# A change to a kernel

A Trainium2 kernel in raw Bass. Each change is traced through the code before it is run; then its result is given, and at the end why.

## The inputs

From the reference program:

~~~python
D_MODEL = 1024
BATCH = 1
SEQ = 256
DEPTH = 2
N_HEADS = 16
HEAD_DIM = D_MODEL // N_HEADS
CONV_WIDTH = 31
D_FF = ((8 * D_MODEL // 3) + 127) // 128 * 128
N_EXPERTS = 8
TOP_K = 2
Q_BLOCK = 128
EPS = 1e-6
N_A_LAYERS = (DEPTH + 1) // 2
N_B_LAYERS = DEPTH - N_A_LAYERS
N_DENSE = (DEPTH + 1) // 2
N_MOE = DEPTH // 2
FORGET_BIAS_MEAN = 2.0
DEPTH_2 = 1
HEAD_DIM_2 = 64
MIX_WIDTH = D_MODEL
ATT_HEADS = 8
GDN_HEADS = 8
ATT_WIDTH = ATT_HEADS * HEAD_DIM_2
GDN_WIDTH = GDN_HEADS * HEAD_DIM_2
MOBA_BLOCK = 256
MOBA_TOPK = 3
MOBA_QCHUNK = 32
GDN_CHUNK = 64
CONV_WIDTH_2 = 4
D_FF_2 = 4 * D_MODEL
REL_BUCKETS = 32
REL_MAX_EXACT = 16
REL_MAX_DIST = 128
IN_SIZES = [ATT_WIDTH, ATT_WIDTH, ATT_WIDTH, 3 * GDN_WIDTH, GDN_WIDTH, GDN_HEADS, GDN_HEADS]
IN_COLS = sum(IN_SIZES)
_drawn_inputs = setup_inputs
def setup_inputs(seed=0):
    out = dict(first_inputs(seed))
    for name, value in second_inputs(seed + 1).items():
        if name != "x":
            out[name + "_2"] = value
    return out
def setup_inputs(seed=0):
    import zlib
    import numpy as np
    out = dict(_drawn_inputs(seed))
    spreads = {}
    factors = {}
    for name, (base, spread) in spreads.items():
        noise = np.random.default_rng([zlib.crc32(name.encode()), seed]).standard_normal(out[name].shape)
        drawn = base * np.exp(spread * noise) if base else spread * noise
        out[name] = __import__('jax').numpy.asarray(drawn.astype(out[name].dtype))
    for name, factor in factors.items():
        out[name] = (out[name] * factor).astype(out[name].dtype)
    return out
~~~

## The kernel

This version passes the check below. Parts that the changes do not touch are left out, as marked.

~~~python
from contextlib import ExitStack
import numpy as np
import concourse.bass as bass
from concourse import mybir
F32 = mybir.dt.float32
I32 = mybir.dt.int32
F32R = mybir.dt.float32r
ALU = mybir.AluOpType
ACT = mybir.ActivationFunctionType
AX = mybir.AxisListType.X
P = 128
D = 1024
SEQ = 256
TT = SEQ // P
DC = D // P
EPS = 1e-6
NEG = -1e30
HEADS = 16
DH = 64
TAPS = 31
FF = 2816
FT = FF // P
EXPERTS = 8
ATT2 = 512
GH = 8
# ... lines 26 to 29 left out
BUCKETS = 32
LEVELS = 6
# ... lines 32 to 36 left out
N_WIN, N_WOUT, N_FFN, N_Q, N_KV, N_O = 4, 2, 17, 2, 4, 2
NATIVE = N_WIN + N_WOUT
N_PRE = NATIVE + N_FFN + N_Q + N_KV + N_O
PER_EXPERT = 17
RAW = 3
# ... lines 42 to 45 left out
FREE = RING
# ... lines 47 to 56 stand in the diff
N_CONST = TOKENS + TT
VEC = {}
N_VEC = 0
# ... lines 60 to 62 left out
    VEC[_name] = N_VEC
    N_VEC += _n
WF, WAB, WR = 0, DC * HEADS, DC * (HEADS + 2 * GH)
N_NARROW = DC * (HEADS + EXPERTS + 2 * GH)
R_RB, R_ALOG, R_DT, R_NORM = 0, 8, 16, 24
N_ROW = 24 + DH
def shape_constants():
# ... lines 70 to 72 left out
    tables = {
# ... lines 74 to 96 left out
    bias = np.zeros((BUCKETS, 2 * HK), np.float32)
# ... lines 98 to 104 left out
        self.full, self.free, self.uses, self.at, self.next = full, free, [0] * 8, {}, 0
    def add(self, name):
        b = self.next
        self.at[name] = (b, self.uses[b])
        self.uses[b] += 1
        self.next = (b + 1) % 8
    def add_at(self, name, b):
        self.at[name] = (b, self.uses[b])
        self.uses[b] += 1
# ... lines 114 to 120 left out
def build(nc, dr, out, dbg=None):
    with ExitStack() as ctx:
        def sb(name, cols, dt=F32):
            return ctx.enter_context(nc.sbuf_tensor(name, [P, cols], dt))
        sems = {}
        def S(name):
            if name not in sems:
                sems[name] = ctx.enter_context(nc.semaphore(name))
            return sems[name]
# ... lines 130 to 141 left out
        big, big_r = sb2("big", 8192)
        f1, f1_r = sb2("f1", 2048)
        f2, f2_r = sb2("f2", 2048)
        f3, f3_r = sb2("f3", 2048)
        g1 = sb("g1", 2048)
        gb = sb("gb", 2 * D)
        cst = sb("cst", N_CONST)
        vec = sb("vec", N_VEC)
        nar = sb("nar", N_NARROW)
        row = sb("row", N_ROW)
        ss = sb("ss", 16)
        mid, mid_r = sb2("mid", 512)
# ... lines 154 to 156 left out
        ps = [ctx.enter_context(nc.psum_tensor(f"ps{b}", [P, 512], F32)) for b in range(8)]
        X = x_t[:, :].rearrange("p (t d) -> p t d", t=TT)
        H = h_t[:, :].rearrange("p (t d) -> p t d", t=TT)
        HT = ht_t[:, :].rearrange("p (c s) -> p c s", c=DC)
# ... lines 161 to 167 left out
        pre = Banks([S(f"full{b}") for b in range(8)], [S(f"free{b}") for b in range(8)])
        post = Banks(pre.full, pre.free)
# ... lines 170 to 189 left out
        for i in range(DC):
            pre.add(("gate", i))
# ... lines 192 to 203 stand in the diff
        plan_norm(pre, 2)
# ... lines 205 to 212 left out
        plan_norm(pre, 3)
# ... lines 214 to 220 stand in the diff
        for tt in range(TT):
# ... lines 222 to 229 left out
        for tt in range(TT):
            for j in range(3):
                post.add(("tm", tt, j))
        for tt in range(TT):
            post.add(("v2", tt))
        plan_attention(post, 1, GH)
        for tt in range(TT):
# ... lines 237 to 239 left out
        for tt in range(TT):
# ... lines 241 to 243 left out
        for n, tt in (("C0", 0), ("QK", 0), ("QK", 1), ("C0", 1)):
# ... lines 245 to 255 left out
        for tt in range(TT):
# ... lines 257 to 262 left out
        for tt in range(TT):
# ... lines 264 to 272 left out
        for tt in range(TT):
# ... lines 274 to 280 stand in the diff
        def opened(pe, B, name):
            b, k = B.at[name]
            if k:
                pe.wait_ge(B.free[b], k)
            return ps[b]
        def closed(B, name, ins):
            ins.then_inc(B.full[B.at[name][0]], 1)
        def filled(eng, B, name):
            b, k = B.at[name]
            eng.wait_ge(B.full[b], k + 1)
            return ps[b]
        def let_go(B, name, ins):
            b, k = B.at[name]
            ins.then_inc(B.free[b], 1)
            return B.free[b], k + 1
# ... lines 296 to 308 left out
        ATH = big_r[:, 0:1024].rearrange("p (b f s) -> p b f s", b=2, f=2)
        ATL = big_r[:, 1024:2048].rearrange("p (b f s) -> p b f s", b=2, f=2)
# ... lines 311 to 318 left out
        UPAD = SEQ + TAPS - 1
        U = big[:, 0:DC * UPAD].rearrange("p (c s) -> p c s", c=DC)
# ... lines 321 to 325 left out
        DIAG = ([f1[:, t * P:(t + 1) * P] for t in range(16)] + [h_t[:, t * P:(t + 1) * P] for t in range(16)]
                + [big[:, 8192 - (t + 1) * P:8192 - t * P] for t in range(30)]
# ... lines 328 to 341 stand in the diff
        HTGL = f1_r[:, 1024:2048].rearrange("p (c s) -> p c s", s=P)
# ... lines 343 to 351 left out
        ATEH = f2_r[:, 0:1024].rearrange("p (b n) -> p b n", b=2)
# ... lines 353 to 409 left out
        def pre_unit(h):
# ... lines 411 to 417 stand in the diff
        block = ctx.enter_context(nc.Block())
        def half_of(t, k):
            return t[:, k * HALF:(k + 1) * HALF]
        def ring_half(h):
            k = h % RING
# ... lines 423 to 439 stand in the diff
                if n >= RAW + NATIVE:
                    sp.wait_ge(S("p_split"), pre_last_half(n - RAW) + 1)
                elif n >= RAW:
                    sp.wait_ge(S("used"), n - RAW + 1)
# ... lines 444 to 523 left out
            ch(nc.gpsimd.tensor_copy(SLOT_OF[:, 4:8], block))
# ... lines 525 to 534 stand in the diff
                if n == EXPERTS:
# ... lines 536 to 543 stand in the diff
            for tt in range(TT):
                pool.wait_ge(S("h_ready"), 7 + tt)
# ... lines 546 to 552 stand in the diff
            for n in range(2 * TT):
# ... lines 554 to 556 left out
            pool.dma_start(LIST, dr["list"].rearrange("a p k -> p a k")).then_inc(S("pool_moved"), 16)
# ... lines 558 to 560 left out
                nc.gpsimd.tensor_scalar(PX[:, tt, :], C("iota"), CP[:, tt:tt + 1], None, ALU.is_equal).then_inc(S("last_sel"), 1)
# ... lines 562 to 572 left out
            pool.sem_inc(S("e_turn"), 1)
            for k in range(2):
                for tt in range(TT):
                    pool.indirect_dma_start(X[:, tt, :], None, items, bass.IndirectOffsetOnAxis(ap=SLOT_OF[:, 4 + 2 * k + tt:5 + 2 * k + tt], axis=0),
                                            compute_op=ALU.add).then_inc(S("y_in"), 16)
# ... lines 578 to 600 stand in the diff
                for j in range(4):
                    bank = filled(act, B, ("T", u, j))
                    for gname, pair in gains:
                        for c in range(2 * j, 2 * j + 2):
# ... lines 605 to 610 stand in the diff
                bank = filled(eng, B, ("T", u, j))
                for gname, dst in gains:
# ... lines 613 to 622 left out
                eng.sem_inc(B.free[B.at[("T", u, j)][0]], 1)
        ht_count = {0: 0, 3: 1}
        x_before = {1: 0, 2: 2, 3: 4, 7: 6}
# ... lines 626 to 639 left out
                        dve.sem_inc(B.free[B.at[("T", u, j - 1)][0]], 1)
            dve.wait_ge(S("ht_lo"), n)
            dve.sem_inc(B.free[B.at[("T", u, 3)][0]], 1)
# ... lines 643 to 645 left out
        def norm_dve(dve, ch, B, u, order, gains):
            for tt in range(TT):
                root(dve, ch, tt, order)
                if u == 3:
                    dve.wait_ge(S("ld_gb0"), 32)
                    ins = nc.vector.scalar_tensor_tensor(H[:, tt, :], X[:, tt, :], ss[:, 6 + tt:7 + tt], gb[:, 0:D], ALU.mult, ALU.mult)
                else:
                    ins = nc.vector.tensor_scalar(H[:, tt, :], X[:, tt, :], ss[:, 6 + tt:7 + tt], None, ALU.mult)
                ins.then_inc(S("h_ready"), 1)
# ... lines 655 to 660 stand in the diff
            if owed:
                ins.then_inc(S(owed.pop()), 1)
            return ins
# ... lines 664 to 671 left out
                        ins = nc.tensor.transpose(bank[:, o:o + P], H[:, tt, c * P:(c + 1) * P], C("ident"))
# ... lines 673 to 700 left out
        def high_pre(act, quarter_of=None):
            h = todo["high_pre"] if quarter_of == 0 else count("high_pre")
            n, part = pre_unit(h)
            k = (n - N_PRE) % RAW
            act.wait_ge(S(f"ld_w{k}"), 16 * sum(1 for m in range(n + 1) if (m - N_PRE) % RAW == k))
            if h >= SPLIT:
                act.wait_ge(S("p_used"), h - SPLIT + 1)
            if quarter_of is None:
                nc.scalar.activation(half_of(wh, h % SPLIT), half_of(raw, 2 * k + part), ACT.Copy).then_inc(S("p_high"), 1)
            else:
                nc.scalar.activation(quarter(half_of(wh, h % SPLIT), quarter_of), quarter(half_of(raw, 2 * k + part), quarter_of),
                                     ACT.Copy).then_inc(S("p_high" if quarter_of else "p_quarter"), 1)
        def low_pre(dve, quarter_of=None):
# ... lines 714 to 727 left out
        def high_post(act):
# ... lines 729 to 735 left out
            nc.scalar.activation(half_of(wh, h % SPLIT), half_of(raw, 2 * (n % RAW) + part), ACT.Copy).then_inc(S("b_high"), 1)
        def low_post(dve):
            h = count("low_post")
            n, part = h // 2, h % 2
            dve.wait_ge(S("b_high"), h + 1)
# ... lines 741 to 746 stand in the diff
                    nc.scalar.activation(SGF[:, i % 2, 0:SEQ], bank[:, 0:SEQ], ACT.Silu).then_inc(S("f_silu"), 1)
                    high_pre(act)
# ... lines 749 to 755 stand in the diff
                for i in (2 * s, 2 * s + 1):
                    bank = filled(dve, pre, ("ff", i))
                    dve.wait_ge(S("f_silu"), i + 1)
                    ins = nc.vector.tensor_tensor(PRF[:, i % 2, 0:SEQ], bank[:, SEQ:2 * SEQ], SGF[:, i % 2, 0:SEQ], ALU.mult)
                    let_go(pre, ("ff", i), ins)
                    low_pre(dve)
# ... lines 762 to 768 stand in the diff
        def mlp_act(act):
# ... lines 770 to 791 left out
        def attention_act(act, B, a, heads, base, beside={}):
# ... lines 793 to 836 left out
        def gather_act(act, misc, half, bank=ps[7]):
            act.wait_ge(S("e_misc"), misc)
            nc.scalar.activation(gathered(HTGH, half), bank[:, :], ACT.Copy).then_inc(S("e_hh"), 1)
        def gather_low(dve, n, half, bank=ps[7]):
# ... lines 841 to 843 left out
        def mix_act(act, name):
            for tt in range(TT):
                for c in range(2):
                    bank = filled(act, post, (name, tt, c))
                    at = tt * D + c * 512
                    nc.scalar.activation(ht_t[:, at:at + 512], bank[:, :], ACT.Square, scale=D ** -0.5,
                                         accum_out=ss[:, 8 + 2 * tt + c:9 + 2 * tt + c]).then_inc(S("post_sq"), 1)
                act.wait_ge(S("post_eps"), (name == "mlp") * TT + tt + 1)
                act.wait_ge(S("post_sq"), 2 * TT * (name == "mlp") + 2 * tt + 2)
# ... lines 853 to 864 stand in the diff
# ... lines 865 to 868 left out
            for tt in range(TT):
                bank = filled(act, post, ("z", tt))
                ins = nc.scalar.activation(ZS[:, tt, :], bank[:, :], ACT.Silu)
# ... lines 872 to 878 stand in the diff
            act.wait_ge(S("ab_ready"), 1)
            ch(nc.scalar.activation(BETA, TMP[1], ACT.Exp, scale=-1.0))
# ... lines 881 to 883 left out
            nc.scalar.activation(TMP[3][:, 0, :], row[:, R_ALOG:R_ALOG + GH], ACT.Exp).then_inc(S("ab_exp"), 1)
            nc.scalar.activation(IDR, C("ident"), ACT.Copy).then_inc(S("nar_high"), 1)
            nc.scalar.activation(BDR, C("blockdecay"), ACT.Copy).then_inc(S("nar_high"), 1)
            high_post(act)
            act.wait_ge(S("gc_ready"), 1)
# ... lines 889 to 894 stand in the diff
# ... lines 895 to 925 left out
            for j in range(2):
# ... lines 927 to 932 stand in the diff
                if tt == 0:
                    high_post(act)
                act.wait_ge(S("o_ms"), tt + 1)
                nc.scalar.activation(TMP[1][:, tt, :], TMP[0][:, tt, :], ACT.Sqrt, scale=1.0 / DH,
                                     bias=cst[:, EPSCOL:EPSCOL + 1]).then_inc(S("o_root"), 1)
            high_post(act)
            for tt in range(TT):
                bank = filled(act, post, ("og", tt))
                nc.scalar.activation(MG.hi[:, :, tt], bank[:, :].rearrange("p (c s) -> p c s", s=P), ACT.Copy).then_inc(S("mg_high"), 1)
            high_post(act)
            high_post(act)
# ... lines 944 to 952 stand in the diff
# ... lines 953 to 958 left out
                for n in range(i * per, min((i + 1) * per, len(DIAG))):
                    w = VEC["w_dw"] + TAP_OF[n][1] * DC + TAP_OF[n][0]
                    nc.scalar.activation(DIAG[n], C("ident"), ACT.Copy, scale=vec[:, w:w + 1]).then_inc(S("diag"), 1)
            for i in CONV_PE:
                bank = filled(act, pre, ("cv", i))
                ins = nc.scalar.activation(CV[:, i, :], bank[:, 0:SEQ], ACT.Identity, bias=V("b_dw", i))
# ... lines 965 to 970 stand in the diff
            bank = filled(act, pre, ("var",))
# ... lines 972 to 982 stand in the diff
            norm_act(act, pre, 1, "x_done", 1, [("ffn0", HT1)])
# ... lines 984 to 990 stand in the diff
                high_pre(act)
            for n in range(4):
                high_pre(act)
            nc.scalar.activation(IDA, C("ident"), ACT.Copy).then_inc(S("nar_high"), 1)
            nc.scalar.activation(CAU, C("causal"), ACT.Copy).then_inc(S("nar_high"), 1)
            bank = filled(act, pre, ("f",))
            ins = nc.scalar.activation(FA[0:HEADS, 0, :], bank[0:HEADS, 0:SEQ], ACT.Identity,
                                       bias=V("b_f", 0)[0:HEADS, :])
# ... lines 999 to 1006 left out
            high_pre(act)
            norm_act(act, pre, 3, "x_done", 3, [(None, HT)])
# ... lines 1009 to 1014 stand in the diff
            for h in range(2):
                act.wait_ge(S(f"ld_e{h}"), 16)
                nc.scalar.activation(half_of(wh, h), ring_half(h), ACT.Copy).then_inc(S("high"), 1)
# ... lines 1018 to 1024 stand in the diff
            with act.Fori(0, n_items) as i:
# ... lines 1026 to 1029 left out
                def tile_t(s):
                    w = 512 if s < 5 else 256
                    act.wait_ge(S("e_tr"), i * 6 + (s + 1))
                    nc.scalar.activation(ATEH[:, s % 2, 0:w], ps[6][:, 0:w], ACT.Copy).then_inc(S("e_ath"), 1)
# ... lines 1034 to 1040 stand in the diff
                    item_output(act, i, "e_ysh", c)
# ... lines 1042 to 1087 left out
        def attention_dve(dve, ch, B, a, heads, base, beside=None):
# ... lines 1089 to 1172 left out
                nc.vector.tensor_scalar(PG[:, tt, :], C("iota"), POSI[:, tt, 0:1], None, ALU.is_equal).then_inc(S("e_pg"), 1)
# ... lines 1174 to 1226 left out
        def per_head(a, tt=None):
# ... lines 1228 to 1230 left out
        def delta_dve(dve, ch):
# ... lines 1232 to 1263 left out
            dve.sem_inc(S("glog"), 1)
            for tt in range(TT):
                b, k = post.at[("z", tt)]
# ... lines 1267 to 1273 stand in the diff
                    low_post(dve)
# ... lines 1275 to 1326 left out
        def scan_dve(dve, ch):
# ... lines 1328 to 1452 left out
            low_post(dve)
            low_post(dve)
# ... lines 1455 to 1462 stand in the diff
                bank = filled(dve, pre, ("a", i))
                b, k = pre.at[("gate", i)]
                dve.wait_ge(pre.free[b], k + 1)
# ... lines 1466 to 1500 left out
            glu(6)
# ... lines 1502 to 1507 stand in the diff
            for i in range(DC):
                nc.vector.scalar_tensor_tensor(CV[:, i, :], bank[:, 0:SEQ], -1.0 / D, CV[:, i, :], ALU.mult,
# ... lines 1510 to 1521 left out
            dve.wait_ge(S("gb0_used"), 2)
            add_four(dve, pre, "wout", "x_done", None)
            norm_dve(dve, ch, pre, 1, 1, [("ffn0", HT1)])
            low_pre(dve)
# ... lines 1526 to 1532 stand in the diff
                low_pre(dve)
            ch(nc.vector.memset(FA[0:HEADS, 3, :], 1.0))
# ... lines 1535 to 1632 left out
                                               ALU.mult, ALU.mult).then_inc(S("x_first"), 1)
# ... lines 1634 to 1644 stand in the diff
            scan_dve(dve, ch)
# ... lines 1646 to 1651 left out
        def _(pe):
            ident = C("ident")
# ... lines 1654 to 1660 left out
                return slot(k)
# ... lines 1662 to 1667 stand in the diff
                return half_of(wh, h % SPLIT), half_of(wl, h % SPLIT)
            def half_used(B):
                used("p_used" if B is pre else "b_used")
            def three(bank, xh, xl, h, l, start, stop):
                first = nc.tensor.matmul(bank, xh, h, start=start, stop=False)
# ... lines 1673 to 1676 left out
            def features(B, name, pair, ready=None):
                h, l = (t.rearrange("p (c n) -> p c n", c=DC) for t in half_unit_of(B))
                bank = opened(pe, B, name)
                for i in range(2):
                    o = bank[:, i * SEQ:(i + 1) * SEQ].rearrange("p (t s) -> p t s", t=TT)
                    for c in range(DC):
                        if ready and i == 0:
                            ready(c)
                        first, ins = three(o, h[:, c, i * P:(i + 1) * P], l[:, c, i * P:(i + 1) * P], pair.hi[:, c], pair.lo[:, c],
# ... lines 1686 to 1756 left out
                                ins = nc.tensor.matmul(bank[:, lo:hi], C("anti"), HKBS[h // 4][:, h % 4, SEQ - nk:SEQ],
                                                       start=False, stop=True)
# ... lines 1759 to 1788 left out
            def heads_in_rows(B, name, a, n, done):
                bank = opened(pe, B, name)
                pe.wait_ge(S("att_out"), done + n + 1)
                for c in range(2 * n, 2 * n + 2):
                    for tt in range(TT):
# ... lines 1794 to 1801 stand in the diff
                w = unit().rearrange("p (c n) -> p c n", c=DC)
# ... lines 1803 to 1807 left out
            for i in CONV_PE + (DC - 1,):
# ... lines 1809 to 1812 left out
                for n in mine:
                    t = TAP_OF[n][1]
                    ins = nc.tensor.matmul(bank[:, 0:SEQ], DIAG[n], U[:, i, t:t + SEQ], start=(n == mine[0]), stop=(n == mine[-1]))
# ... lines 1816 to 1821 stand in the diff
                    pe.wait_ge(S("conv_pe"), CONV_PE.index(c) + 1)
                else:
                    pe.wait_ge(S("conv"), CONV_DVE.index(c) + 1)
                ins = nc.tensor.matmul(bank[:, 0:SEQ], C("ones"), CV[:, c, :], start=(c == 0), stop=(c == DC - 1))
            closed(pre, ("mu",), ins)
            bank = opened(pe, pre, ("var",))
            for c in range(DC):
                pe.wait_ge(S("squares"), c + 1)
# ... lines 1830 to 1836 stand in the diff
                if s:
                    pe.wait_ge(S("f_at"), 2 * s)
# ... lines 1839 to 1845 stand in the diff
                features(pre, ("k", n), HTK, (lambda c: lows_ready(2, c, 1, 2)) if n == 0 else None)
# ... lines 1847 to 1849 left out
            for c in range(DC):
                first, ins = three(bank[0:HEADS, 0:SEQ].rearrange("p (t s) -> p t s", t=TT), wfh[:, c, :], wfl[:, c, :],
# ... lines 1852 to 1867 left out
            for c in range(2):
                for k in range(2):
                    if c == 0:
                        for n in (2 * k, 2 * k + 1):
# ... lines 1872 to 1877 stand in the diff
            for tt in range(TT):
                for c in range(DC):
                    if tt == 0:
                        pe.wait_ge(S("ht_dve" if c // 2 % 2 else "ht_act"), 4 * ht_count[3] + c // 4 * 2 + c % 2 + 1)
# ... lines 1882 to 1887 stand in the diff
            e8 = EXPERTS
            nc.tensor.matmul(bank[:, 0:e8], C("before"), RT[:, 0, :], start=True, stop=True)
            nc.tensor.matmul(bank[:, e8:2 * e8], C("ones"), RT[:, 0, :], start=True, stop=False)
            nc.tensor.matmul(bank[:, e8:2 * e8], C("before"), RT[:, 1, :], start=False, stop=True)
            nc.tensor.matmul(bank[:, 2 * e8:3 * e8], C("ones"), RT[:, 0, :], start=True, stop=False)
            ins = nc.tensor.matmul(bank[:, 2 * e8:3 * e8], C("ones"), RT[:, 1, :], start=False, stop=True)
            closed(pre, ("pos",), ins)
            def gather(half, free_from, pg, bank=ps[7]):
# ... lines 1896 to 1898 left out
                for c in range(4 * half, 4 * half + 4):
                    for n, (tt, part) in enumerate(((0, GH_), (1, GH_), (0, GL_), (1, GL_))):
                        ins = nc.tensor.matmul(bank[:, (c % 4) * P:(c % 4 + 1) * P], part[:, tt, c * P:(c + 1) * P], PG[:, tt, :],
                                               start=(n == 0), stop=(n == 3))
# ... lines 1903 to 1914 stand in the diff
            pe.wait_ge(S("routed"), 1)
            n_items = pe.value_load(nit[0:1, 0:1], min_val=EXPERTS, max_val=EXPERTS + 3)
            with pe.Fori(0, n_items) as i:
# ... lines 1918 to 1923 left out
                def product(bank, n):
                    per = HALF // n
                    for part in range(DC // per):
                        h, l = (t.rearrange("p (c n) -> p c n", c=per) for t in half_unit())
                        for c in range(per):
                            k = part * per + c
                            first, ins = three(bank[:, 0:n], HTGH[:, k, :], HTGL[:, k, :], h[:, c, :], l[:, c, :],
# ... lines 1931 to 1988 left out
            for n in range(4):
                pe.wait_ge(S("last_out"), 3 if n % 2 else 2)
                ins = nc.tensor.matmul(ps[n][:, :], PTX[:, (n // 2) * P:(n // 2 + 1) * P], YS[:, (n % 2) * 512:(n % 2 + 1) * 512],
# ... lines 1992 to 2001 stand in the diff
            for k in range(2):
# ... lines 2003 to 2005 left out
            for tt in range(TT):
                for c in range(DC):
                    first, ins = three(bank[:, tt * 16:(tt + 1) * 16], HT1.hi[:, c, tt], HT1.lo[:, c, tt], wabh[:, c, :], wabl[:, c, :],
# ... lines 2009 to 2191 left out
            for tt in range(TT):
                b, k = post.at[("og", tt)]
# ... lines 2194 to 2200 stand in the diff
                    pe.wait_ge(S("f_at"), FT + s)
                    down(post, "mlp", s - 1, FT2 // 2)
            pe.wait_ge(S("f_at"), FT + FT2 // 2)
# ... lines 2204 to 2211 left out
        at = 0
# ... lines 2213 to 2272 left out
    vec = np.zeros((P, N_VEC), np.float32)
# ... lines 2274 to 2284 left out
    narrow = np.concatenate([ktile(w).reshape(P, -1) for w in
                             (inp["w_kvf"][:, 2 * D:], w2[:, 7 * ATT2:], inp["router_w"][0])], axis=1)
    const, bias = shape_constants()
# ... lines 2288 to 2298 left out
def kernel(**inputs):
# ... lines 2300 to 2303 left out
    dr = {k: nc.dram_tensor("in_" + k, a.shape, F32, kind="ExternalInput").ap() for k, a in arrays.items()}
    dr["scratch"] = nc.dram_tensor("scratch", (GH, HK), F32).ap()
    dr["tokens"] = nc.dram_tensor("tokens", (SEQ, D), F32).ap()
    dr["list"] = nc.dram_tensor("list", (EXPERTS + 4, P, 2), F32).ap()
    dr["items"] = nc.dram_tensor("items", (EXPERTS + 4, P, D), F32).ap()
# ... lines 2309 to 2313 left out
~~~

## The check

Each version is built for the chip and then run in the instruction-level simulator with its race detector on. The run must end, and the outputs must be finite and agree with the reference within bounds. A version can fail by a data race, a semaphore race, a deadlock, NaN or inf, wrong values, a read of memory that it has not written, or a refusal by the build. The simulator fills memory that was never written with NaN and refuses most reads of bytes that still belong to an earlier tile.

## Change 1, to the kernel above

~~~diff
--- before.py
+++ after.py
@@ -47,10 +47,11 @@
 FFN_HALVES = FT + FT // 2
 N_POST = 3 + 3 + 1 + 2 + 16
 POST0 = N_PRE + EXPERTS * PER_EXPERT
-CONST_NAMES = ["ident", "anti", "causal", "blockdecay", "before", "ones", "iota", "tri64", "all64"]
+CONST_NAMES = ["anti", "causal", "blockdecay", "before", "ones", "iota", "tri64", "all64"]
 CONST = {n: i * P for i, n in enumerate(CONST_NAMES)}
 LEVEL0 = len(CONST_NAMES) * P
-IOTA8 = LEVEL0 + LEVELS * P
+CONST["ident"] = LEVEL0 + LEVELS * P
+IOTA8 = CONST["ident"] + P
 EPSCOL = IOTA8 + EXPERTS
 TOKENS = EPSCOL + 1
 HK = 384
@@ -192,12 +193,13 @@
             pre.add(("a", i))
         for i in CONV_PE + (DC - 1,):
             pre.add(("cv", i))
+        pre.add(("hk",))
         pre.add(("mu",))
         pre.add(("var",))
         plan_four(pre, "wout")
         plan_norm(pre, 1)
         for i in range(FT):
-            pre.add_at(("ff", i), i % 4)
+            pre.add_at(("ff", i), (i + 1) % 4)
         for tt in range(TT):
             for c in range(2):
                 pre.add_at(("ffd", tt, c), 4 + 2 * tt + c)
@@ -214,7 +216,6 @@
         pre.add(("logits",))
         pre.add(("pos",))
         post.uses = list(pre.uses)
-        post.add(("hk",))
         plan_norm(post, 5)
         for n in range(6):
             post.add(("g", n))
@@ -274,7 +275,7 @@
             post.add(("og", tt))
         plan_norm(post, 7)
         for i in range(FT2 // 2):
-            post.add_at(("up", i), i % 4)
+            post.add_at(("up", i), (i + 3) % 4)
         for tt in range(TT):
             for c in range(2):
                 post.add_at(("mlp", tt, c), 4 + 2 * tt + c)
@@ -328,14 +329,15 @@
                 + [ring[:, 3 * UNIT + t * P:3 * UNIT + (t + 1) * P] for t in range(SHARED)])
         TAP_OF = [(i, t) for i in CONV_PE for t in range(TAPS)] + [(DC - 1, t) for t in range(TAPS - SHARED, TAPS)]
         assert DC * (UPAD + SEQ) + 30 * P <= 8192 and len(DIAG) == len(TAP_OF)
-        QZS = [t.rearrange("p (h s) -> p h s", s=SEQ) for t in (big[:, 0:HEADS * SEQ], g1[:, :])]
-        PRS = [big[:, at:at + 768].rearrange("p (b n) -> p b n", b=2) for at in (4096, 6272)]
-        PTS = [big[:, at:at + 768].rearrange("p (b n) -> p b n", b=2) for at in (4864, 7040)]
-        NL = big[:, 5632:5632 + SEQ]
-        IDA, CAU = big_r[:, 6912:6912 + P], big_r[:, 6912 + P:6912 + 2 * P]
-        NLH, NLL = big_r[:, 7168:7168 + 3 * P], big_r[:, 7168 + 3 * P:7168 + 6 * P]
+        QZS = [t.rearrange("p (h s) -> p h s", s=SEQ) for t in (big[:, 4096:8192], g1[:, :])]
+        HKR = g1[0:GH, 2 * HK:3 * HK]
+        PRS = [big[:, at:at + 768].rearrange("p (b n) -> p b n", b=2) for at in (0, 6272)]
+        PTS = [big[:, at:at + 768].rearrange("p (b n) -> p b n", b=2) for at in (768, 7040)]
+        NL = big[:, 1536:1536 + SEQ]
+        IDA, CAU = big_r[:, 2816:2816 + P], big_r[:, 2816 + P:2816 + 2 * P]
+        NLH, NLL = big_r[:, 3072:3072 + 3 * P], big_r[:, 3072 + 3 * P:3072 + 6 * P]
         SUMS = rt[:, 96:128].rearrange("p (t h) -> p t h", t=TT)
-        FA = big[:, 5888:5888 + 4 * SEQ].rearrange("p (b s) -> p b s", b=4)
+        FA = big[:, 1792:1792 + 4 * SEQ].rearrange("p (b s) -> p b s", b=4)
         KT = f1[:, :].rearrange("p (c s) -> p c s", s=SEQ)
         HKBS = [t[:, 1024:2048].rearrange("p (h s) -> p h s", s=SEQ) for t in (f1, f3)]
         HTGH = f1_r[:, 0:1024].rearrange("p (c s) -> p c s", s=P)
@@ -411,7 +413,7 @@
             if h < FFN_HALVES:
                 return NATIVE + h // 2, h % 2
             return NATIVE + N_FFN + (h - FFN_HALVES) // 2, (h - FFN_HALVES) % 2
-        todo = {"high_pre": 0, "low_pre": 0, "half_pre": 0, "high_post": 2, "low_post": 2, "half_post": 0}
+        todo = {"high_pre": 0, "low_pre": 0, "half_pre": 0, "high_post": 2, "low_post": 2, "half_post": 0, "tables": 0}
         def count(name):
             todo[name] += 1
             return todo[name] - 1
@@ -423,17 +425,24 @@
             return half_of(raw, k) if k < 2 * RAW else (big[:, 4096:6144], f3[:, :], big[:, 0:2048])[k - 2 * RAW]
         @block.sync
         def _(sp):
-            sp.dma_start(X, dr["x"].rearrange("(t p) d -> p t d", p=P)).then_inc(S("ld_x"), 16)
-            sp.dma_start(cst[:, :], dr["const"]).then_inc(S("ld_const"), 16)
+            first = slice(CONST["ident"], N_CONST)
+            sp.dma_start(X[:, 0, :], dr["x"][0:P, :]).then_inc(S("ld_x0"), 16)
+            sp.dma_start(cst[:, first], dr["const"][:, first]).then_inc(S("ld_ident"), 16)
+            sp.dma_start(X[:, 1, :], dr["x"][P:SEQ, :]).then_inc(S("ld_x1"), 16)
             sp.dma_start(vec[:, :], dr["vec"]).then_inc(S("ld_vec"), 16)
-            sp.dma_start(nar[:, :], dr["narrow"]).then_inc(S("ld_narrow"), 16)
-            sp.dma_start(row[:, :], dr["rows"].partition_broadcast(P)).then_inc(S("ld_vec"), 16)
-            sp.dma_start(gb[:, 0:D], dr["gains"][0, :].partition_broadcast(P)).then_inc(S("ld_gb0"), 16)
-            sp.dma_start(gb[:, D:2 * D], dr["gains"][1, :].partition_broadcast(P)).then_inc(S("ld_gb1"), 16)
-            sp.dma_start(g1[0:BUCKETS, 0:2 * HK], dr["bias"]).then_inc(S("ld_narrow"), 16)
+            def later_loads():
+                rest = slice(0, CONST["ident"])
+                sp.dma_start(cst[:, rest], dr["const"][:, rest]).then_inc(S("ld_const"), 16)
+                sp.dma_start(nar[:, :], dr["narrow"]).then_inc(S("ld_narrow"), 16)
+                sp.dma_start(row[:, :], dr["rows"].partition_broadcast(P)).then_inc(S("ld_narrow"), 16)
+                sp.dma_start(gb[:, 0:D], dr["gains"][0, :].partition_broadcast(P)).then_inc(S("ld_gb0"), 16)
+                sp.dma_start(gb[:, D:2 * D], dr["gains"][1, :].partition_broadcast(P)).then_inc(S("ld_gb1"), 16)
+                sp.dma_start(g1[0:BUCKETS, 0:2 * HK], dr["bias"]).then_inc(S("ld_narrow"), 16)
             ws = dr["ws"]
             for n in range(N_PRE):
-                if n == NATIVE:
+                if n == 2:
+                    later_loads()
+                if n == NATIVE + RAW:
                     sp.wait_ge(S("gb0_used"), 2)
                     sp.dma_start(gb[:, 0:D], dr["gains"][4, :].partition_broadcast(P)).then_inc(S("ld_gb0"), 16)
                 k = (n - N_PRE) % RAW
@@ -525,10 +534,6 @@
         @block.gpsimd
         def _(pool):
             nc.gpsimd.memset(U[:, :, 0:TAPS - 1], 0.0).then_inc(S("pad"), 1)
-            pool.wait_ge(S("ld_gb0"), 16)
-            pool.wait_ge(S("h_ready"), 2)
-            for tt in range(TT):
-                nc.gpsimd.tensor_tensor(X[:, tt, :], X[:, tt, :], gb[:, 0:D], ALU.add).then_inc(S("gb0_used"), 1)
             nc.gpsimd.memset(wl[:, 0:D].bitcast(F32), 0.0).then_inc(S("pool_steps"), 1)
             pool.wait_ge(S("pool_steps"), 1)
             for n in range(EXPERTS, EXPERTS + 4):
@@ -536,8 +541,19 @@
                     pool.dma_start(dr["list"].rearrange("a p k -> p a k"), wl[:, 0:2 * (EXPERTS + 4)].bitcast(F32).rearrange(
                         "p (a k) -> p a k", k=2)).then_inc(S("pool_moved"), 16)
                 pool.dma_start(dr["items"][n, :, :], wl[:, 0:D].bitcast(F32)).then_inc(S("pool_moved"), 16)
-            pool.wait_ge(S("x_done"), 4)
-            nc.gpsimd.memset(big[:, 0:HEADS * SEQ], 0.0).then_inc(S("pad"), 1)
+            pool.wait_ge(S("ld_gb0"), 16)
+            pool.wait_ge(S("silu_y"), 8)
+            for tt in range(TT):
+                nc.gpsimd.tensor_tensor(X[:, tt, :], X[:, tt, :], gb[:, 0:D], ALU.add).then_inc(S("gb0_used"), 1)
+            b, k = pre.at[("hk",)]
+            pool.wait_ge(pre.free[b], k + 1)
+            nc.gpsimd.tensor_tensor(HKR, HKR, g1[0:GH, HK:2 * HK], ALU.add).then_inc(S("pool_steps"), 1)
+            pool.wait_ge(S("pool_steps"), 2)
+            pool.dma_start(dr["scratch"], HKR).then_inc(S("hk_out"), 16)
+            pool.wait_ge(S("hk_out"), 16)
+            nc.gpsimd.memset(g1[:, :], 0.0).then_inc(S("pad"), 1)
+            pool.wait_ge(S("f_silu"), 2)
+            nc.gpsimd.memset(QZS[0], 0.0).then_inc(S("pad"), 1)
             pool.wait_ge(S("att_done"), 1)
             nc.gpsimd.memset(PTX, 0.0).then_inc(S("pad"), 1)
             nc.gpsimd.memset(GS, 0.0).then_inc(S("pad"), 1)
@@ -546,7 +562,7 @@
                 pool.dma_start(dr["tokens"][tt * P:(tt + 1) * P, :], H[:, tt, :]).then_inc(S("pool_moved"), 16)
             pool.wait_ge(S("routed"), 1)
             ch = Chain(pool, "pool_steps")
-            ch.n = 1
+            ch.n = 2
             slots_of_tokens(pool, ch)
             lists = dr["list"].rearrange("a p k -> (a p) k")
             items = dr["items"].rearrange("a p n -> (a p) n")
@@ -578,23 +594,24 @@
                 pool.wait_ge(S("y_in"), 16 * TT * (k + 1))
             pool.wait_ge(S("experts_done"), 2)
             nc.gpsimd.memset(GU_[:, :, 0:TAPS2 - 1], 0.0).then_inc(S("pad"), 1)
-            pool.wait_ge(S("hk_ready"), 1)
-            nc.gpsimd.memset(g1[:, :], 0.0).then_inc(S("pad"), 1)
-            pool.dma_start(dr["scratch"], f1[0:GH, 0:HK]).then_inc(S("hk_out"), 16)
-            pool.wait_ge(S("hk_out"), 16)
             for h in range(GH):
                 src = bass.AP(dr["scratch"].tensor, h * HK, [[1, P], [1, SEQ]])
                 pool.dma_start(HKBS[h // 4][:, h % 4, :], src).then_inc(S("hk_in"), 16)
             filled(pool, post, ("ab",))
             nc.gpsimd.memset(GTP, 0.0).then_inc(S("pad"), 1)
+        def table_for(act, function):
+            at = 496 + count("tables")
+            nc.scalar.activation(mid[0:1, at:at + 1], cst[0:1, 0:1], function)
         def norm_act(act, B, u, ready, order, gains):
-            for tt in range(TT):
-                act.wait_ge(S(ready), 16 if u == 0 else x_before.get(u, 0) + tt + 1)
+            if u in (1, 2, 3, 4):
+                table_for(act, ACT.Sqrt)
+            for tt in range(TT):
+                act.wait_ge(S(f"ld_x{tt}" if u == 0 else ready), 16 if u == 0 else x_before.get(u, 0) + tt + 1)
                 nc.scalar.activation(H[:, tt, :], X[:, tt, :], ACT.Square, scale=D ** -0.5,
                                      accum_out=ss[:, tt:tt + 1]).then_inc(S("sumsq"), 1)
                 act.wait_ge(S("sumsq"), 2 * order + tt + 1)
                 if u == 0 and tt == 0:
-                    act.wait_ge(S("ld_const"), 16)
+                    act.wait_ge(S("ld_ident"), 16)
                 nc.scalar.activation(ss[:, 4 + tt:5 + tt], ss[:, tt:tt + 1], ACT.Sqrt,
                                      bias=cst[:, EPSCOL:EPSCOL + 1]).then_inc(S("root"), 1)
             if u in split_base:
@@ -605,6 +622,8 @@
                             src = bank[:, (c % 2) * SEQ:(c % 2 + 1) * SEQ].rearrange("p (t s) -> p t s", t=TT)
                             nc.scalar.activation(pair.hi[:, c], src, ACT.Copy, scale=V(gname, c)).then_inc(S("ht_hi"), 1)
             elif gains:
+                if u == 0:
+                    act.wait_ge(S("ld_vec"), 16)
                 transposed(act, B, u, gains, 0)
         def transposed(eng, B, u, gains, half):
             for j in range(half, 4, 2):
@@ -655,6 +674,8 @@
             if u in split_base:
                 lows_dve(dve, B, u, gains)
             elif gains:
+                if u == 0:
+                    dve.wait_ge(S("ld_vec"), 16)
                 transposed(dve, B, u, gains, 1)
         owed = []
         def pay(ins):
@@ -741,6 +762,7 @@
             nc.vector.tensor_tensor(half_of(wl, h % SPLIT), half_of(raw, 2 * (n % RAW) + part),
                                     half_of(wh, h % SPLIT).bitcast(F32), ALU.subtract).then_inc(S("b_split"), 1)
         def ffn_act(act):
+            table_for(act, ACT.Silu)
             for s in range(FT // 2):
                 for i in (2 * s, 2 * s + 1):
                     bank = filled(act, pre, ("ff", i))
@@ -749,7 +771,7 @@
                     b, k = pre.at[("ff", i)]
                     act.wait_ge(pre.free[b], k + 1)
                     nc.scalar.activation(ATH[:, s % 2, i % 2, :], PRF[:, i % 2, 0:SEQ], ACT.Copy).then_inc(S("f_ath"), 1)
-                if s:
+                if 0 < s < FT // 2 - 1:
                     high_pre(act)
         def ffn_dve(dve):
             for s in range(FT // 2):
@@ -762,7 +784,7 @@
                     dve.wait_ge(S("f_ath"), i + 1)
                     nc.vector.tensor_tensor(ATL[:, s % 2, i % 2, :], PRF[:, i % 2, 0:SEQ], ATH[:, s % 2, i % 2, :].bitcast(F32),
                                             ALU.subtract).then_inc(S("f_at"), 1)
-                if s:
+                if 0 < s < FT // 2 - 1:
                     low_pre(dve)
         def two(a):
             return a.rearrange("p f s -> p (f s)")
@@ -853,12 +875,13 @@
                 nc.scalar.activation(ss[:, 4 + tt:5 + tt], ss[:, 9 + 2 * tt:10 + 2 * tt], ACT.Sqrt,
                                      bias=ss[:, 8 + 2 * tt:9 + 2 * tt]).then_inc(S("post_root"), 1)
         def delta_act(act, ch):
-            act.wait_ge(S("pad"), 5)
+            act.wait_ge(S("pad"), 6)
             for n in range(6):
                 bank = filled(act, post, ("g", n))
                 ins = nc.scalar.activation(GU_[:, 2 * n:2 * n + 2, TAPS2 - 1:UP2], bank[:, :].rearrange("p (i s) -> p i s", i=2), ACT.Copy)
                 let_go(post, ("g", n), ins)
                 high_post(act)
+            table_for(act, ACT.Silu)
             def silu(n):
                 act.wait_ge(S("g_conv"), n + 1)
                 nc.scalar.activation(GF[:, n, :], GF[:, n, :], ACT.Silu).then_inc(S("g_silu"), 1)
@@ -872,7 +895,6 @@
                 let_go(post, ("z", tt), ins)
             for n in range(6, 12):
                 silu(n)
-            act.wait_ge(S("pad"), 6)
             for n in range(2):
                 queries_act(act, post, "q2", n)
                 high_post(act)
@@ -889,6 +911,7 @@
             nc.scalar.activation(EG, GC, ACT.Exp).then_inc(S("eg"), 1)
             nc.scalar.activation(EGL, TMP[4], ACT.Exp).then_inc(S("eg"), 1)
             nc.scalar.activation(GLAST, GLAST, ACT.Exp).then_inc(S("eg"), 1)
+            table_for(act, ACT.Sqrt)
             act.wait_ge(S("l2_ready"), 1)
             nc.scalar.activation(SC2, SC2, ACT.Sqrt).then_inc(S("l2_root"), 1)
         def scan_act(act, ch):
@@ -927,6 +950,7 @@
                 bank = filled(act, post, ("MAT", j))
                 nc.scalar.activation(MA.hi[:, 2 * j:2 * j + 2], bank[:, :].rearrange("p (c t s) -> p c t s", t=TT, s=P),
                                      ACT.Copy).then_inc(S("ma_high"), 1)
+            table_for(act, ACT.Sqrt)
             for tt in range(TT):
                 bank = filled(act, post, ("o", tt))
                 nc.scalar.activation(OSQ[:, tt, :], bank[:, :], ACT.Square).then_inc(S("o_sq"), 1)
@@ -944,9 +968,10 @@
         @block.scalar
         def _(act):
             ch = Chain(act, "act_steps")
-            act.wait_ge(S("ld_vec"), 32)
-            norm_act(act, pre, 0, "ld_x", 0, [("mix0", HT)])
-            act.wait_ge(S("ld_const"), 16)
+            act.wait_ge(S("pad"), 1)
+            nc.scalar.activation(ss[0:1, 15:16], U[0:1, 0, 0:1], ACT.Sqrt)
+            norm_act(act, pre, 0, "", 0, [("mix0", HT)])
+            table_for(act, ACT.Sigmoid)
             per = -(-len(DIAG) // DC)
             for i in range(DC):
                 bank = filled(act, pre, ("gate", i))
@@ -965,6 +990,10 @@
                 s, k = let_go(pre, ("cv", i), ins)
                 act.wait_ge(s, k)
                 act.sem_inc(S("conv_pe"), 1)
+            act.wait_ge(S("ld_narrow"), 48)
+            bank = filled(act, pre, ("hk",))
+            ins = nc.scalar.activation(HKR, bank[0:GH, 0:HK], ACT.Copy)
+            let_go(pre, ("hk",), ins)
             for i in range(DC):
                 act.wait_ge(S("centred"), i + 1)
                 nc.scalar.activation(SQ[:, i, :], CV[:, i, :], ACT.Square).then_inc(S("squares"), 1)
@@ -972,11 +1001,11 @@
             nc.scalar.activation(MUV, bank[:, 0:SEQ], ACT.Sqrt, scale=1.0 / D, bias=cst[:, EPSCOL:EPSCOL + 1]).then_inc(S("ln_root"), 1)
             act.wait_ge(S("ln_root"), 1)
             act.sem_inc(pre.free[pre.at[("var",)][0]], 1)
+            table_for(act, ACT.Silu)
             for i in range(DC):
                 act.wait_ge(S("ln_y"), i + 1)
                 nc.scalar.activation(HT[:, i, :], CV[:, i, :], ACT.Silu, scale=V("ln_g", i),
                                      bias=V("ln_b", i)).then_inc(S("silu_y"), 1)
-            act.wait_ge(S("ld_narrow"), 32)
             nc.scalar.activation(NH, nar[:, 0:WR], ACT.Copy).then_inc(S("nar_high"), 1)
             high_pre(act)
             high_pre(act)
@@ -984,7 +1013,8 @@
             high_pre(act)
             ffn_act(act)
             norm_act(act, pre, 2, "x_done", 2, [("mix1", HTQ), ("kv", HTK)])
-            act.wait_ge(S("pad"), 2)
+            high_pre(act)
+            act.wait_ge(S("pad"), 3)
             high_pre(act)
             for n in range(4):
                 queries_act(act, pre, "q", n)
@@ -1009,6 +1039,7 @@
             for tt in range(TT):
                 act.wait_ge(S("h_ready"), 7 + tt)
                 nc.scalar.activation(GH_[:, tt, :], H[:, tt, :], ACT.Copy).then_inc(S("tok_high"), 1)
+            table_for(act, ACT.Exp)
             act.wait_ge(S("gap"), 1)
             nc.scalar.activation(rt[:, 60:62], rt[:, 58:60], ACT.Exp).then_inc(S("gap_exp"), 1)
             act.wait_ge(S("p_used"), todo["high_pre"])
@@ -1018,7 +1049,7 @@
             for half in range(2):
                 gather_act(act, half + 1, half, ps[6 + half])
             act.wait_ge(S("routed"), 1)
-            act.wait_ge(S("pad"), 4)
+            act.wait_ge(S("pad"), 5)
             act.sem_inc(S("y_out"), 1)
             act.sem_inc(S("e_gs"), 1)
             n_items = act.value_load(nit[0:1, 0:1], min_val=EXPERTS, max_val=EXPERTS + 3)
@@ -1034,7 +1065,7 @@
                 def high(*halves):
                     for h in halves:
                         high_part(act, i, h)
-                nc.scalar.activation(mid[0:1, 508:509], cst[0:1, 0:1], ACT.Silu)
+                table_for(act, ACT.Silu)
                 high(2)
                 act.wait_ge(S("y_out"), i * 16 + 1)
                 for c in range(2):
@@ -1267,7 +1298,6 @@
                 dve.wait_ge(post.free[b], k + 1)
             ch(nc.vector.tensor_tensor(heads(ZS), heads(ZS), row[:, R_NORM:R_NORM + DH].unsqueeze(1).unsqueeze(1).to_broadcast([P, TT, GH, DH]),
                                        ALU.mult))
-            dve.wait_ge(S("hk_out"), 16)
             for n in range(2):
                 keys_dve(dve, post, "k2", n)
                 if n == 0:
@@ -1455,8 +1485,6 @@
         @block.vector
         def _(dve):
             ch = Chain(dve, "dve_steps")
-            dve.wait_ge(S("ld_const"), 16)
-            dve.wait_ge(S("ld_vec"), 32)
             norm_dve(dve, ch, pre, 0, 0, [("mix0", HT)])
             dve.wait_ge(S("pad"), 1)
             def glu(i):
@@ -1502,6 +1530,8 @@
             taps(6)
             glu(7)
             taps(7, TAPS - SHARED)
+            dve.wait_ge(S("ld_const"), 16)
+            dve.wait_ge(S("ld_narrow"), 48)
             dve.wait_ge(S("conv"), len(CONV_DVE))
             dve.wait_ge(S("conv_pe"), len(CONV_PE))
             bank = filled(dve, pre, ("mu",))
@@ -1526,7 +1556,7 @@
             ffn_dve(dve)
             add_four(dve, pre, "ffd", "x_done", None)
             norm_dve(dve, ch, pre, 2, 2, [("mix1", HTQ), ("kv", HTK)])
-            for n in range(5):
+            for n in range(6):
                 low_pre(dve)
             for n in range(4):
                 keys_dve(dve, pre, "k", n)
@@ -1634,11 +1664,6 @@
             dve.wait_ge(S("x_first"), 2)
             dve.sem_inc(S("gb1_used"), 1)
             low_post(dve)
-            bank = filled(dve, post, ("hk",))
-            ins = nc.vector.tensor_tensor(f1[0:GH, 0:HK], bank[0:GH, 0:HK], g1[0:GH, HK:2 * HK], ALU.add)
-            s, k = let_go(post, ("hk",), ins)
-            dve.wait_ge(s, k)
-            dve.sem_inc(S("hk_ready"), 1)
             norm_dve(dve, ch, post, 5, 5, [("pre_mix", HT1)])
             delta_dve(dve, ch)
             attention_dve(dve, ch, post, 1, GH, HEADS, lambda h: scaled(dve, ch, h))
@@ -1662,6 +1687,17 @@
             def used(sem="used"):
                 assert not owed
                 owed.append(sem)
+            def keep_busy(B, name, n, used=False):
+                if used:
+                    b, k = B.at[name]
+                    pe.wait_ge(B.free[b], k + 1)
+                    bank = ps[b]
+                else:
+                    bank = opened(pe, B, name)
+                for k in range(n):
+                    ins = nc.tensor.matmul(bank[:, :], ident, cst[:, 0:512], start=True, stop=True)
+                    if k == 0:
+                        pay(ins)
             def half_unit_of(B):
                 h = count("half_pre" if B is pre else "half_post")
                 pe.wait_ge(S("p_split" if B is pre else "b_split"), h + 1)
@@ -1794,8 +1830,7 @@
                         o = (c % 2) * SEQ + tt * P
                         ins = nc.tensor.transpose(bank[:, o:o + P], OTS[a][:, tt, c * P:(c + 1) * P], ident)
                 closed(B, name, ins)
-            pe.wait_ge(S("ld_const"), 16)
-            pe.wait_ge(S("ld_vec"), 32)
+            pe.wait_ge(S("ld_ident"), 16)
             norm_pe(pe, pre, 0, 1)
             ht_ready(pe, 0)
             for u in range(N_WIN):
@@ -1816,6 +1851,12 @@
                     if n == mine[0]:
                         pay(ins)
                 closed(pre, ("cv", i), ins)
+            pe.wait_ge(S("ld_vec"), 16)
+            pe.wait_ge(S("ld_narrow"), 48)
+            bank = opened(pe, pre, ("hk",))
+            ins = nc.tensor.matmul(bank[0:GH, 0:HK], vec[0:BUCKETS, VEC["relb"]:VEC["relb"] + GH], g1[0:BUCKETS, 0:HK], start=True, stop=True)
+            closed(pre, ("hk",), ins)
+            pe.wait_ge(S("ld_const"), 16)
             bank = opened(pe, pre, ("mu",))
             for c in range(DC):
                 if c in CONV_PE:
@@ -1830,7 +1871,9 @@
                 ins = nc.tensor.matmul(bank[:, 0:SEQ], C("ones"), SQ[:, c, :], start=(c == 0), stop=(c == DC - 1))
             closed(pre, ("var",), ins)
             token_tiles(pre, "wout", HT)
+            keep_busy(pre, ("T", 1, 0), 2)
             norm_pe(pe, pre, 1, 2)
+            keep_busy(pre, ("ffd", 0, 0), 1)
             for s in range(FT // 2):
                 for i in (2 * s, 2 * s + 1):
                     features(pre, ("ff", i), HT1, (lambda c: lows_ready(1, c)) if i == 0 else None)
@@ -1839,7 +1882,9 @@
                     down(pre, "ffd", s - 1, FT // 2)
             pe.wait_ge(S("f_at"), FT)
             down(pre, "ffd", FT // 2 - 1, FT // 2)
+            keep_busy(pre, ("T", 2, 0), 7)
             norm_pe(pe, pre, 2, 3)
+            keep_busy(pre, ("q", 0), 1)
             for n in range(4):
                 features(pre, ("q", n), HTQ, (lambda c: lows_ready(2, c, 0, 2)) if n == 0 else None)
             for n in range(4):
@@ -1872,6 +1917,7 @@
                             b, x = pre.at[("OT", n)]
                             pe.wait_ge(pre.free[b], x + 1)
                     tokens(pre, [("wo", tt, c) for tt in range(TT)], HTK, 4 * k, k == 0, k == 1)
+            keep_busy(pre, ("T", 3, 0), 3)
             norm_pe(pe, pre, 3, 4)
             wr = nar[:, WR:WR + DC * EXPERTS].rearrange("p (c n) -> p c n", c=DC)
             bank = opened(pe, pre, ("logits",))
@@ -1882,6 +1928,7 @@
                     ins = nc.tensor.matmul(bank[:, tt * EXPERTS:(tt + 1) * EXPERTS], HT[:, c, tt * P:(tt + 1) * P], wr[:, c, :],
                                            start=(c == 0), stop=(c == DC - 1))
             closed(pre, ("logits",), ins)
+            keep_busy(pre, ("pos",), 4)
             pe.wait_ge(S("chosen"), 1)
             bank = opened(pe, pre, ("pos",))
             RT = rt[:, 128 + 80:144 + 80].rearrange("p (t e) -> p t e", t=TT)
@@ -1903,12 +1950,13 @@
                         if n == 0:
                             pay(ins)
                 ins.then_inc(S("e_misc"), 1)
+            keep_busy(pre, ("logits",), 2, True)
             for b in range(8):
                 pe.wait_ge(pre.free[b], pre.uses[b])
             pe.wait_ge(S("tok_low"), 2)
             gather(0, None, 2, ps[6])
             gather(1, None, 2)
-            pe.wait_ge(S("pad"), 4)
+            pe.wait_ge(S("pad"), 5)
             for n in range(4):
                 ins = nc.tensor.matmul(ps[4 + n // 2][:, (n % 2) * SEQ:(n % 2 + 1) * SEQ], PTX[:, 0:P], PTX, start=True, stop=True)
             ins.then_inc(S("e_used"), SPLIT)
@@ -1992,10 +2040,7 @@
                                        start=True, stop=True)
                 ins.then_inc(S("last_full"), 1)
             pe.wait_ge(S("experts_done"), 2)
-            pe.wait_ge(S("ld_narrow"), 32)
-            bank = opened(pe, post, ("hk",))
-            ins = nc.tensor.matmul(bank[0:GH, 0:HK], vec[0:BUCKETS, VEC["relb"]:VEC["relb"] + GH], g1[0:BUCKETS, 0:HK], start=True, stop=True)
-            closed(post, ("hk",), ins)
+            keep_busy(post, ("T", 5, 0), 11)
             norm_pe(pe, post, 5, 5)
             for n in range(6):
                 features(post, ("g", n), HT1, (lambda c: lows_ready(5, c)) if n == 0 else None)
@@ -2194,7 +2239,9 @@
                 pe.wait_ge(post.free[b], k + 1)
             for c in range(2):
                 tokens(post, [("mix", tt, c) for tt in range(TT)], MG, 0, False, True)
+            keep_busy(post, ("T", 7, 0), 6)
             norm_pe(pe, post, 7, 6)
+            keep_busy(post, ("mlp", 0, 0), 1)
             for s in range(FT2 // 2):
                 features(post, ("up", s), HT1, (lambda c: lows_ready(7, c)) if s == 0 else None)
                 if s:
~~~

### Trace

1. Hunks in diff order.
- Constants: `ident` moves behind the level tables; column 0 of `cst` becomes `anti`; `IOTA8`, `EPSCOL` and `TOKENS` follow `ident`.
- Bank plan: `("hk",)` moves from `post` to `pre`; `ff` uses banks `(i + 1) % 4`, `up` uses `(i + 3) % 4`.
- Buffers: `QZS[0]` moves to `big[:, 4096:8192]`; `HKR` is new in `g1`; `PRS[0]`, `PTS[0]`, `NL`, `IDA`, `CAU`, `NLH`, `NLL` and `FA` move below 4096.
- `todo["tables"]` is added.
- Sync: `x` is split over `ld_x0` and `ld_x1`; `cst` is split over `ld_ident` and `ld_const`; `later_loads` is issued at `n == 2`; the second `gb0` load moves to `n == NATIVE + RAW`.
- Pool: the `X` plus `gb` add moves; the relative-bias rows are summed and stored early; the memsets are reordered.
- `table_for` is added, writing `mid` and reading `cst`; it is called in many ACT places.
- ACT, DVE and PE waits on `ld_const`, `ld_vec` and `ld_narrow` move; the numbers waited on `pad` change; one `high_pre` and one `low_pre` move.
- PE: `keep_busy` is added, and the `hk` matmul is moved.

2. `pad` counts. The increments in Pool order are `U` 1, `g1` 2, `QZS[0]` 3, `PTX` 4, `GS` 5, `GU_` 6, `GTP` 7. ACT waits for 3 before `queries_act`, 5 before the experts and 6 in `delta_act`; PE waits for 5 before reading `PTX`. `g1` is now zeroed at 2, so the removed second wait is covered by 3. The counts agree.

3. `hk` path. PE waits `ld_vec` 16 and `ld_narrow` 48. The latter has exactly three loads of 16 (narrow, rows, bias), so 48 means that all three landed. The matmul fills bank rows 0:8, columns 0:384. ACT copies these to `HKR`, which is `g1[0:8, 768:1152]`, disjoint from the bias columns 0:768. Does Pool read the bias before it lands? Pool waits `pre.free` for `hk`, incremented by an ACT copy that itself followed `ld_narrow` 48. The sum sets `pool_steps` to 2, the DMA waits for that, and the `g1` memset waits `hk_out` 16. `ch.n = 2` matches the two increments. This closes in order, and neither Pool operand is in PSUM.

4. Prefetch count. FT // 2 is 11. The old condition gave `high_pre` at s = 1..10, ten calls; the new one gives s = 1..9, nine calls, plus one after norm 2. On DVE nine calls and `range(6)` replace ten and `range(5)`. Both totals are unchanged.

5. `gb0`. Could the moved Pool add overwrite `X` while norm 0 still reads it, or block SP? It waits `silu_y` 8, which follows the whole convolution stage. SP at n = 9 waits `gb0_used` 2; the native units 0..3 needed to reach `silu_y` are already issued by then, so there is no cycle. The second `gb` load follows the add.

6. `keep_busy`. It reads `ident` and `cst[:, 0:512]`, so it needs both halves of `cst`. The first call is after `token_tiles(pre, "wout", HT)`, later in PE order than `pe.wait_ge(S("ld_const"), 16)`. It uses 512 fp32 columns, one bank, and waits for the named bank to be free; the later group opens the same bank on PE itself. The call with `used=True` waits for the free after `logits`. Nothing here remains open.

7. Early loads on ACT. SP's order is `X[:, 0]`, the columns from `CONST["ident"]` on, `X[:, 1]`, `vec`, weight unit 0, weight unit 1, then `later_loads`, whose first DMA is `cst[:, 0:CONST["ident"]]` with `ld_const`. With eight names and six levels, `CONST["ident"]` is 14 * 128 = 1792. So `ld_ident` covers columns 1792 upward, and columns 0..1791 arrive only with `ld_const`.
ACT's first instruction avoids `cst`: it waits `pad` 1 and reads `U[0:1, 0, 0:1]`, zeroed by Pool. Norm 0 then waits `ld_x0`, `ld_ident` for `EPSCOL`, `ld_x1` and `ld_vec`. The square root's bias is in the loaded part, and `transposed` uses `vec` only.

8. The next ACT instruction is `table_for(act, ACT.Sigmoid)`. Its body is `nc.scalar.activation(mid[0:1, at:at + 1], cst[0:1, 0:1], function)`. Which wait brings column 0? The diff deletes `act.wait_ge(S("ld_const"), 16)` exactly where this call now stands. For u = 0 `norm_act` makes no `table_for` call, and its waits are `ld_x0`, `sumsq`, `ld_ident`, `ld_x1`, `ld_vec`, the filled T banks and `ht_act`.
Could another engine carry the order? PE's T transposes follow `ld_ident` and `h_ready`; PE waits `ld_const` only before `mu`. DVE's `h_ready` follows `root`; DVE waits `ld_const` only before the mean. Pool supplied `pad` 1 with no wait. None of these follows `ld_const`, so no chain exists.

9. Could issue order on SP save it? `later_loads` follows the other loads, so a semaphore of an earlier DMA says nothing about it; the Trainium skill's DMA page states that nothing orders DMAs across the 16 engines and that the completion semaphore is the ordering available. The unordered pair is therefore the DMA's write of `cst[0:1, 0:1]` and the ACT read. The target in `mid` is a scratch cell, so its value reaches no printed output, but the read itself is still unordered.

10. Timing only decides the shape. Two weight units stand ahead of the constants: with `raw` holding 2 * RAW halves and a half of 2048 columns (`big[:, 4096:6144]`), each unit is 128 * 4096 * 4 bytes, 2 MiB. The two need about 10 microseconds at the rates the skill gives. The read may meet bytes not yet written, filled with NaN, or a DMA in flight. Either way no semaphore separates them.

11. Other `table_for` calls. Those at norm 1, `ffn_act` and beyond come after the mean, whose consumers depend on DVE's and PE's `ld_const` waits. The Silu call before `silu_y` follows the `var` bank, which follows them too. Only the Sigmoid call is exposed. `count("tables")` reaches about a dozen, and columns from 496 stay below 512.

12. Weighing: the moved `hk`, pad numbers and prefetch counts hold up. The Sigmoid table warm-up reads column 0 of `cst` against the deferred constant load with no wait on any path, on every schedule. The race detector should report that pair early in the run; a report as an unwritten read is the second possibility.

Verdict before the run: it fails with a data race (chance of passing: 6 in 100).

### Result

The version read memory that it had not written, or went out of bounds.

~~~text
RuntimeError: Attempt to read data for sbuf tensor cst (id: 25) accessed memory that's uninitialized
~~~

## Trying a fix

Step 8 found this: the uninitialized tensor `cst` in the message is what the Sigmoid call of `table_for` reads at `cst[0:1, 0:1]`, without `ld_const`. Reading column `CONST["ident"]`, already covered by the `ld_ident` wait, keeps the deferred load.

~~~diff
--- before.py
+++ after.py
@@ -602,5 +602,5 @@
         def table_for(act, function):
             at = 496 + count("tables")
-            nc.scalar.activation(mid[0:1, at:at + 1], cst[0:1, 0:1], function)
+            nc.scalar.activation(mid[0:1, at:at + 1], cst[0:1, CONST["ident"]:CONST["ident"] + 1], function)
         def norm_act(act, B, u, ready, order, gains):
             if u in (1, 2, 3, 4):
~~~

Every `table_for` call follows the `ld_ident` wait in norm 0 on ACT, so the new column has landed by then. Its value is finite for all the functions used. No count or wait changes. The remaining risk is a later fault hidden until now: the moved buffers in `big`, the scratch columns of `mid` from 496, or the moved constants, whose uses partly lie in left-out lines. Chance of passing: 82 in 100.

The patched version passed the check.

The pass confirms that the missing wait behind the Sigmoid call was the fault stopping the run; the patched version was not run on a chip. The patch cures it: the operand now lies in columns that ACT has waited for, with no wait added and the deferred load kept. Putting back ACT's `ld_const` wait before that call would also mend it, but ACT would then wait there for the deferred part.

## Why change 1 failed

The rule is that even the operand of a dummy activation like this one, whose value is discarded, must have been written before the read; it comes from the stated check, which counts a read of unwritten memory as a failure. Before the change, ACT's `act.wait_ge(S("ld_const"), 16)` covered the whole of `cst`, loaded by one DMA.

On a chip (not run) the call only selects a table. Its value goes to a scratch cell of `mid` that no printed line reads, so likely only the checker objects.

The trace in hindsight. Steps 7 and 8 found the read and the missing wait. Step 10's "Either way no semaphore separates them" is true as well. The wrong turn is step 12's "The race detector should report that pair early in the run", carried into the verdict of a data race. Step 10 had named bytes not yet written as one case, and step 12 put that case second without settling whether the bytes were still unwritten at the read.

The code pointed to that. `later_loads` is issued behind two units of 2 MiB, which step 10 itself put at about 10 microseconds, while ACT needs only `x`, the `ident` part, `vec` and a short norm before the call. The check also lists a read of unwritten memory as a failure of its own, and no printed line wrote `cst[0:1, 0:1]` earlier. The exact times are not printed, so this was the likelier order and not a certain one.

Recounted: 1792, the `pad` counts, the prefetch counts and `ld_narrow` 48 hold. The trace named no second fault, and the patched version showed none.

To carry over. When a load is split and its tail deferred, check that even dummy operands lie in the part already waited for. If nothing wrote those bytes before, ask whether the early read meets unwritten memory before forecasting a race.
